# A change to a kernel

A Trainium2 kernel in raw Bass. Each change is traced through the code before it is run; then its result is given, and at the end why.

## The inputs

From the reference program:

~~~python
D_MODEL = 1024
BATCH = 1
SEQ = 256
DEPTH = 2
GRID_W = 64
RMS_EPS = 1e-6
NA_HEADS = 8
NA_HEAD_DIM = 64
NA_WIDTH = NA_HEADS * NA_HEAD_DIM
NA_KR = 8
NA_KC = 16
NA_QC = 16
NA_KCB = 2 * NA_QC
NA_NCB = GRID_W // NA_QC
FN_GROUPS = 8
FN_GROUP_DIM = 64
FN_WIDTH = FN_GROUPS * FN_GROUP_DIM
EVEN_IN = 3 * NA_WIDTH + FN_WIDTH
EVEN_MIX = NA_WIDTH + FN_WIDTH
ML_HEADS = 8
ML_QK_DIM = 64
ML_V_DIM = 128
ML_QK_WIDTH = ML_HEADS * ML_QK_DIM
ML_WIDTH = ML_HEADS * ML_V_DIM
ML_CHUNK = 64
ODD_IN = 2 * ML_QK_WIDTH + 2 * ML_WIDTH + 4 * ML_HEADS
MOE_GROUPS = 4
MOE_EXPERTS_PER_GROUP = 8
MOE_EXPERTS = MOE_GROUPS * MOE_EXPERTS_PER_GROUP
MOE_TOP_K = 2
MOE_FF = 512
MOE_BLOCK = 256
N_EVEN = (DEPTH + 1) // 2
N_ODD = DEPTH // 2
kernel_name = 'hybrid_natten_fnet_mlstm_hmoe_encoder'
_drawn_inputs = setup_inputs
def setup_inputs(seed: int = 0) -> dict:
    key = jax.random.key(seed)
    ks = jax.random.split(key, 21)
    nrm = lambda k, shape, scale: scale * jax.random.normal(k, shape, jnp.float32)
    gate_base = jnp.asarray([0.0, 3.0, 0.0, 3.0], jnp.float32)[None, :, None]
    od_gate_bias = (gate_base + nrm(ks[9], (N_ODD, 4, ML_HEADS), 0.1)).reshape(N_ODD, 4 * ML_HEADS)
    return {
        'x': nrm(ks[0], (BATCH, SEQ, D_MODEL), 1.0),
        'ev_norm': 1.0 + nrm(ks[1], (N_EVEN, D_MODEL), 0.05),
        'ev_w_in': nrm(ks[2], (N_EVEN, D_MODEL, EVEN_IN), D_MODEL ** -0.5),
        'ev_q_gain': 1.0 + nrm(ks[3], (N_EVEN, NA_HEAD_DIM), 0.05),
        'ev_k_gain': 1.0 + nrm(ks[4], (N_EVEN, NA_HEAD_DIM), 0.05),
        'ev_rel_bias': nrm(ks[5], (N_EVEN, NA_HEADS, 2 * NA_KR - 1, 2 * NA_KC - 1), 0.1),
        'ev_w_out': nrm(ks[6], (N_EVEN, EVEN_MIX, D_MODEL), EVEN_MIX ** -0.5),
        'od_norm': 1.0 + nrm(ks[7], (N_ODD, D_MODEL), 0.05),
        'od_w_in': nrm(ks[8], (N_ODD, D_MODEL, ODD_IN), D_MODEL ** -0.5),
        'od_gate_bias': od_gate_bias,
        'od_h_gain': 1.0 + nrm(ks[10], (N_ODD, ML_WIDTH), 0.05),
        'od_w_out': nrm(ks[11], (N_ODD, ML_WIDTH, D_MODEL), ML_WIDTH ** -0.5),
        'moe_norm': 1.0 + nrm(ks[12], (DEPTH, D_MODEL), 0.05),
        'moe_w_rg': nrm(ks[13], (DEPTH, D_MODEL, MOE_GROUPS), D_MODEL ** -0.5),
        'moe_b_rg': nrm(ks[14], (DEPTH, MOE_GROUPS), 0.01),
        'moe_w_re': nrm(ks[15], (DEPTH, D_MODEL, MOE_EXPERTS), D_MODEL ** -0.5),
        'moe_b_re': nrm(ks[16], (DEPTH, MOE_EXPERTS), 0.01),
        'moe_w_gate': nrm(ks[17], (DEPTH, MOE_EXPERTS, D_MODEL, MOE_FF), D_MODEL ** -0.5),
        'moe_w_up': nrm(ks[18], (DEPTH, MOE_EXPERTS, D_MODEL, MOE_FF), D_MODEL ** -0.5),
        'moe_w_down': nrm(ks[19], (DEPTH, MOE_EXPERTS, MOE_FF, D_MODEL), MOE_FF ** -0.5),
    }
def setup_inputs(seed=0):
    import zlib
    import numpy as np
    out = dict(_drawn_inputs(seed))
    spreads = {}
    factors = {}
    for name, (base, spread) in spreads.items():
        noise = np.random.default_rng([zlib.crc32(name.encode()), seed]).standard_normal(out[name].shape)
        drawn = base * np.exp(spread * noise) if base else spread * noise
        out[name] = jnp.asarray(drawn.astype(out[name].dtype))
    for name, factor in factors.items():
        out[name] = (out[name] * factor).astype(out[name].dtype)
    return out
~~~

## The kernel

This version passes the check below. Parts that the changes do not touch are left out, as marked.

~~~python
from contextlib import ExitStack
import numpy as np
import concourse.bass as bass
from concourse import mybir
P = 128
F32 = mybir.dt.float32
I32 = mybir.dt.int32
ALU = mybir.AluOpType
ACT = mybir.ActivationFunctionType
AX = mybir.AxisListType.X
ENG = mybir.EngineType
D = 1024
T = 256
TT = T // P
DC = D // P
# ... lines 16 to 32 left out
CAP = P // QUAD
# ... lines 34 to 45 left out
C_IDENT = 0
C_TRI = C_IDENT + P
# ... lines 48 to 54 left out
C0_CH = C0_SEQ + TT * 2 * HALF
C0_MASK = C0_CH + 3 * P
C0_SIZE = C0_MASK + GRID_W
C1_MASK = 0
C1_SEL = C1_MASK + 3 * T
C1_SIZE = C1_SEL + HEADS * P
QK_SCALE = (1.0, 64 ** -0.5)
def shape_constants():
    common = np.zeros((P, C_COMMON), np.float32)
    p = np.arange(P)
    common[:, C_IDENT:C_TRI] = np.eye(P)
    common[:, C_TRI:C_ONES] = p[:, None] < p[None, :]
    common[:, C_ONES:C_SLOTID] = 1.0
    common[:, C_SLOTID:C_RANKW] = np.arange(T + CAP)
    common[:, C_RANKW:C_THR] = (EXPERTS - np.arange(EXPERTS)) / (2 * EXPERTS)
    common[:, C_THR:C_COMMON] = CAP * np.arange(1, MAX_ROUNDS + 1) + 0.5
    l0 = np.zeros((P, C0_SIZE), np.float32)
    t = np.arange(T)
    ang = 2 * np.pi * ((t[:, None] * t[None, 0:HALF]) % T) / T
    norm = 1.0 / np.sqrt(T * 64)
    seq = np.concatenate([np.cos(ang), np.sin(ang)], axis=1) * norm
    l0[:, C0_SEQ:C0_CH] = seq.reshape(TT, P, 2 * HALF).transpose(1, 0, 2).reshape(P, -1)
    c = np.arange(64)
    ang = 2 * np.pi * ((c[:, None] * c[None, :]) % 64) / 64
    for j, m in enumerate((np.cos(ang), -np.sin(ang), np.sin(ang))):
        for g in range(2):
            o = C0_CH + j * P + 64 * g
            l0[64 * g:64 * g + 64, o:o + 64] = m
    qc = GRID_W - 1 - p % GRID_W
    lo = np.clip(qc - NA_WIN // 2, 0, GRID_W - NA_WIN)
    kc = np.arange(GRID_W)
    ok = (kc[None, :] >= lo[:, None]) & (kc[None, :] < lo[:, None] + NA_WIN)
    l0[:, C0_MASK:C0_SIZE] = np.where(ok, 0.0, NEG)
    l1 = np.zeros((P, C1_SIZE), np.float32)
    s, tt = p[:, None], t[None, :]
    fw0 = np.where(tt >= s, 0.0, NEG)
    bw1 = np.where(tt <= s + P, 0.0, NEG)
    bw0 = np.where(tt[:, :P] <= s, 0.0, NEG)
    fw1 = np.where(tt[:, :P] >= s, 0.0, NEG)
    l1[:, C1_MASK:C1_SEL] = np.concatenate([fw0, bw1, bw0, fw1], axis=1)
    for h in range(HEADS):
        l1[h % 4 * 32 + h, C1_SEL + h * P:C1_SEL + (h + 1) * P] = 1.0
    return common, l0, l1
# ... lines 98 to 105 stand in the diff
    with ctx:
        def sb(name, width, dt=F32):
            return ctx.enter_context(nc.sbuf_tensor(name, [P, width], dt))
        def sem(name):
            return ctx.enter_context(nc.semaphore(name))
        mem = sb("mem", SLOTS * SLOT + AREA)
        x = sb("x", TT * D)
        g_rows = sb("g_rows", P)
        g_cols = sb("g_cols", G_ROWS)
        g_dealt = sb("g_dealt", 3 * DC)
        cst = sb("cst", C_COMMON)
        w_route = sb("w_route", 2 * DC * ROUTE + CR - ROUTE)
        b_route = sb("b_route", 2 * ROUTE)
        w_gates = sb("w_gates", DC * 32)
        b_gates = sb("b_gates", 32)
        small = sb("small", 96)
        extra_i = sb("items_i", 8, I32)
        psum = ctx.enter_context(nc.psum_tensor("psum", [P, 8, 512], F32))
        def slot(n):
            return mem[:, PLACE[n] * SLOT:(PLACE[n] + 1) * SLOT]
        def carve(at, sizes):
            views, o = {}, 0
            for name, n in sizes:
                views[name] = at[:, o:o + n]
                o += n
            assert o <= at.shape[1], o
            return views
        area = mem[:, SLOTS * SLOT:SLOTS * SLOT + AREA]
        x3 = x[:, :].rearrange("p (t d) -> p t d", t=TT)
        x_in = slot(6)[:, 0:TT * D].rearrange("p (t d) -> p t d", t=TT)
        def g_norm(n):
            return (g_cols[:, G_EV:G_EV + DC], g_dealt[:, 0:DC], g_dealt[:, 2 * DC:3 * DC], g_dealt[:, DC:2 * DC])[n]
        g_moe = (g_norm(1), g_norm(3))
        def xnT_of(n):
            at = area if n % 2 else slot(4) if n == 0 else slot(3)
            return at[:, 0:DC * T].rearrange("p (c t) -> p c t", c=DC)
        ident = cst[:, C_IDENT:C_TRI]
        tri = cst[:, C_TRI:C_ONES]
        ones = cst[:, C_ONES:C_SLOTID]
        slotid = cst[:, C_SLOTID:C_RANKW]
        rankw = cst[:, C_RANKW:C_THR]
        thr = cst[:, C_THR:C_COMMON]
        fold_r = small[:, 40:40 + ROUTE]
        def bank(b):
            return psum[:, b, :]
        def up_bank(e):
# ... lines 152 to 159 stand in the diff
        BANK_C = (4, 2, 4, 6, 4, 6)
        DENSE = {"A": (0, 1, 2, 3, 9, 10), "C": (8, 9, 10, 0, 1, 2, 7, 8)}
        RING = {"B": tuple(range(SLOTS)), "D": (4, 1, 0, 2, 3, 9, 6, 10, 5, 7, 8)}
        landed = [sem(f"landed_{n}") for n in range(SLOTS)]
        used = {ph: sem(f"used_{ph}") for ph in "ABD"}
        total, arrived = [0] * SLOTS, {}
        for ph, n_loads in (("A", n_a), ("B", PIECES), ("C", n_c), ("D", PIECES)):
            for j in range(n_loads):
                if ph in RING and j // 3 == LOOP_AT:
                    continue
                n = DENSE[ph][j] if ph in DENSE else RING[ph][j % SLOTS]
                total[n] += 32 if ph in RING and j == SLOTS else 16
                arrived[ph, j] = (landed[n], total[n])
        def dense_slot(ph, j):
            return slot(DENSE[ph][j])
        def piece_slot(ph, n):
            return slot(RING[ph][n % SLOTS])
        def place(e):
            return e if e < LOOP_AT else e + 1
        def dense_source(ph, j):
            w_in, w_out, order = ((a["ev_w_in"], a["ev_w_out"], range(4)) if ph == "A"
                                  else (a["od_w_in"], a["od_w_out"], ORDER_C))
            w, b = (w_in, order[j]) if j < len(order) else (w_out, j - len(order))
            rows = "(p c) n -> p c n" if ph == "C" and j < len(order) else "(c p) n -> p c n"
            return w[0, :, b * 512:(b + 1) * 512].rearrange(rows, p=P)
        s_load = {n: sem(f"loaded_{n}") for n in
                  ("x", "x_low", "ident", "cst", "lc0", "lc1", "bias", "qkgain", "gains", "gmoe", "route", "gates")}
        s_first = [sem(f"landed_A_first_part_{k}") for k in range(3)]
        s_hd = sem("two_rows_of_last_down_landed")
        s_h3 = sem("third_row_of_last_down_landed")
        s_gh = {ph: sem(f"half_of_first_gate_used_{ph}") for ph in "BD"}
        s_warm = sem("warm_tile_ready")
        s_gr = sem("gains_in_psum")
        s_gc = sem("gains_copied")
        s_x = sem("x_ready")
        s_xd = sem("x_dealt")
        s_ssq = sem("squares_summed")
        s_ms = sem("mean_square_ready")
        s_rt = sem("root_ready")
        s_rs = sem("inv_rms_ready")
        s_xTp = sem("xnT_in_psum")
        s_xTv = sem("xnT_copied")
        s_xTa = sem("xnT_copied_act")
# ... lines 203 to 332 left out
        xc_lo = [xnT_of(2)[:, 0:DC // 2, t * P:(t + 1) * P] for t in range(TT)]
        xc_hi = [xnT_of(2)[:, DC // 2:DC, t * P:(t + 1) * P] for t in range(TT)]
# ... lines 335 to 359 left out
        def acc(g):
            return bank(g).rearrange("p (t n) -> p t n", t=TT), x3[:, :, g * COLS:(g + 1) * COLS]
        def x_by_rows(g):
            q = COLS // DC
            return x3.rearrange("p t (c q) -> p t q c", c=DC)[:, :, g * q:(g + 1) * q, :]
# ... lines 365 to 370 left out
        def _(sp):
            sp.dma_start(ident, a["c_common"][:, C_IDENT:C_TRI]).then_inc(s_load["ident"], 16)
# ... lines 373 to 419 left out
            for n in range(PIECES):
# ... lines 421 to 433 left out
                elif n == 6:
                    sp.wait_ge(s_ssq, 2)
                    sp.wait_ge(s_xTp, 4)
# ... lines 437 to 491 left out
        def _(pool):
# ... lines 493 to 496 left out
            for t in range(TT):
                pool.tensor_copy(x3[:, t].rearrange("p (c q) -> p c q", c=DC),
# ... lines 499 to 550 left out
        def _(act):
# ... lines 552 to 557 left out
            def norm(n):
                for t in range(TT):
# ... lines 560 to 563 left out
                    nc.scalar.activation(SQ[n][:, t * D:(t + 1) * D], (x3 if n else x_in)[:, t], ACT.Square,
# ... lines 565 to 568 left out
            def norm_by_tiles(n):
                act.wait_ge(s_load["gmoe"], 32)
                for t in range(TT):
                    act.wait_ge(s_x, TT * n - 1 + t)
                    nc.scalar.activation(SQ[n][:, t * SQ_STEP:t * SQ_STEP + D], x3[:, t], ACT.Square,
                                         accum_out=small[:, 8 + t:9 + t]).then_inc(s_ssq, 1)
                    act.wait_ge(s_xTp, TURNS_BEFORE[n] + 4 * t + 4)
                    nc.scalar.copy(xnT_of(n)[:, 6:8, t * P:(t + 1) * P],
# ... lines 577 to 631 left out
            for k, name in enumerate(("ev_q_gain", "ev_k_gain")):
                for half in range(2):
                    act.dma_start(small[64 * half:64 * half + 64, k:k + 1],
# ... lines 635 to 729 left out
            def h_squares(h):
                act.wait_ge(s_hb, 2 * (h + 1))
                for t in range(TT):
                    o = (h % 4 * TT + t) * P
                    nc.scalar.activation(C["squares"][:, o:o + P], h_c[:, t, h * ML_DV:(h + 1) * ML_DV],
                                         ACT.Square, accum_out=C["st"][:, 64 + 8 * t + h:65 + 8 * t + h]).then_inc(s_hsq, 1)
            def h_roots(h):
                act.wait_ge(s_hms, h + 1)
                nc.scalar.activation(h_stats(80, h), h_stats(80, h), ACT.Sqrt).then_inc(s_hrt, 1)
            def copy_hT(h):
                act.wait_ge(s_hTp, h + 1)
                nc.scalar.activation(mixT_c[:, h, :], bank(2 + h % 2)[:, 0:T], ACT.Copy,
                                     scale=g_cols[:, G_HEADS + h:G_HEADS + h + 1]).then_inc(s_hTa, 1)
            for h in range(HEADS):
                if h == 1:
                    sigmoid(1, 12)
                if h == 3:
                    copy_hT(0)
                forward(h)
                if h:
                    h_roots(h - 1)
                h_squares(h)
                if h == 3:
                    copy_hT(1)
                elif h > 3:
                    copy_hT(h - 2)
            h_roots(HEADS - 1)
            copy_hT(HEADS - 2)
            copy_hT(HEADS - 1)
            moe("D", 1)
            for g in (1, 3):
                act.wait_ge(ms[1]["final_a"], 2 * TT + g // 2 + 1)
                act.dma_start(out[0].rearrange("(t p) d -> p t d", p=P)[:, :, g * COLS:(g + 1) * COLS],
                              acc(g)[1]).then_inc(s_out, 16)
            act.wait_ge(s_out, 64)
        @block.vector
        def _(dve):
            V = nc.vector
            chain = [0]
            def join(n):
                chain[0] += n
                dve.wait_ge(dvc, chain[0])
            def link(ins):
# ... lines 773 to 783 stand in the diff
                if n == 0:
                    for c in range(DC):
                        dve.wait_ge(s_xTp, c // 4 + 1)
                        V.tensor_scalar(xnT_of(0)[:, c, 0:P], bank(c // 4)[:, c % 4 * P:(c % 4 + 1) * P], g_norm(0)[:, c:c + 1],
                                        None, ALU.mult).then_inc(s_xTv, 1)
                    for k in range(2):
                        dve.wait_ge(s_xTp, TT + k + 1)
                        V.tensor_tensor(xnT_of(0)[:, 4 * k:4 * k + 4, P:T], bank(2 + k).rearrange("p (c t) -> p c t", c=4),
# ... lines 792 to 804 stand in the diff
            def inv_rms(t):
                return small[:, 14 + t:15 + t]
            def root(t):
                return small[:, 12 + t:13 + t]
            def inv_square(t):
                return small[:, 16 + t:17 + t]
            def add_out(ph, nb, t):
                q = 512 // DC
                dve.wait_ge(s_proj[ph], 2 * t + nb + 1)
                dst = x3[:, t].rearrange("p (c q) -> p c q", c=DC)[:, :, nb * q:(nb + 1) * q]
                V.tensor_tensor(dst, dst, bank(4 + 2 * nb + t).rearrange("p (q c) -> p c q", c=DC),
                                ALU.add).then_inc(dvc, 1)
                join(1)
                if nb:
                    dve.sem_inc(s_x, 1)
            def moe(ph, l):
                s = ms[l]
                st = M["st"]
                n = 2 * l + 1
                lg = L3[:, :, 0:GROUPS]
                gm = st[:, 8:10]
                gmb = gm.unsqueeze(2).broadcast_to([P, TT, GROUPS])
                ge = st[:, 0:8].rearrange("p (t g) -> p t g", t=TT)
                w = [M["work"][:, j * 64:(j + 1) * 64] for j in range(8)]
                w4 = [v.rearrange("p (t g e) -> p t g e", t=TT, g=GROUPS) for v in w]
                w3 = [v.rearrange("p (t e) -> p t e", t=TT) for v in w]
                g1 = w[7][:, 0:8].rearrange("p (t g) -> p t g", t=TT)
                g2 = w[1][:, 0:8].rearrange("p (t g) -> p t g", t=TT)
                oh = [M["oh"][:, j * 64:(j + 1) * 64].rearrange("p (t e) -> p t e", t=TT) for j in range(2)]
                m3 = M["mask"].rearrange("p (t e) -> p t e", t=TT)
                best = [M["work"][:, 8 * j:8 * j + 8] for j in range(4)]
                key = M["work"][:, 16:32].rearrange("p (t k) -> p t k", t=TT)
                def copy_tile(t):
                    for p in range(3):
                        dve.wait_ge(s_xTp, TURNS_BEFORE[n] + 4 * t + p + 1)
                        V.tensor_copy(xnT_of(n)[:, 2 * p:2 * p + 2, t * P:(t + 1) * P],
                                      bank(p).rearrange("p (c t) -> p c t", c=2)[:, :, t * P:(t + 1) * P]).then_inc(s_xTv, 1)
                def mean_square(t):
                    dve.wait_ge(s_ssq, 2 * n + t + 1)
                    V.tensor_scalar(small[:, 10 + t:11 + t], small[:, 8 + t:9 + t], 1.0 / D, EPS, ALU.mult, ALU.add).then_inc(s_ms, 1)
                def copy_parts(t):
                    dve.wait_ge(s_lp, TT * l + t + 1)
                    V.tensor_copy(parts_m, bank(6)[:, t * P:(t + 1) * P]).then_inc(s_lpc, 1)
# ... lines 848 to 908 left out
                def select(q):
                    for t in range(TT):
                        for k in range(QUAD):
# ... lines 912 to 914 left out
                            ins = V.tensor_scalar(Ss_m[:, t, k], slotid[:, 0:CAP], rk3[:, t, e:e + 1], inv_rms(t),
                                                  ALU.is_equal, ALU.mult)
                            if e in (QUAD * q + QUAD - 1, STATIC - 1):
                                ins.then_inc(s["sel"], 1)
# ... lines 919 to 1000 left out
            dve.wait_ge(s_load["ident"], 16)
            V.tensor_tensor(fold_r, ident[:, 0:ROUTE], ident[:, CR:CR + ROUTE], ALU.add).then_inc(s_gc, 1)
            dve.wait_ge(s_gc, 1)
            norm(0)
            x1 = [xnT_of(0)[:, 0:DC // 2, t * P:(t + 1) * P] for t in range(TT)]
            x2 = [xnT_of(0)[:, DC // 2:DC, t * P:(t + 1) * P] for t in range(TT)]
            dve.wait_ge(s_xTv, DC + 2)
# ... lines 1008 to 1089 left out
                src = mbank(6 + c).rearrange("p (c t) -> p c t", c=2)
                dst = mixT_a[:, HP + 2 * c:HP + 2 * c + 2]
                V.tensor_copy(dst[:, :, 0:HALF], src[:, :, 0:HALF])
                V.tensor_copy(dst[:, :, HALF:T][:, :, ::-1], src[:, :, HALF:T]).then_inc(s_f2c, 1)
            row_max(0)
            row_max(1)
            inv_sum(0)
            row_max(2)
            inv_sum(1)
            row_max(3)
            row_max(4)
            inv_sum(2)
            copy_f2(0)
            row_max(5)
            inv_sum(3)
            copy_f2(1)
            row_max(6)
            inv_sum(4)
            row_max(7)
            copy_o(0)
            inv_sum(5)
            copy_o(1)
            inv_sum(6)
            inv_sum(7)
            copy_o(2)
            copy_o(3)
            moe("B", 0)
            norm(2)
            st = C["st"]
            def qk_sum(b, t, b_, add, n):
                dve.wait_ge(s_pp, 7 + n)
                V.scalar_tensor_tensor(qkT_c[:, 4 * b:4 * b + 4, t * P:(t + 1) * P], bank(b_).rearrange("p (c t) -> p c t", c=4),
                                       QK_SCALE[b], qkT_c[:, 4 * b:4 * b + 4, add * P:(add + 1) * P],
                                       ALU.mult, ALU.add).then_inc(s_cd, 1)
            def og_sum(t, k, b_, add, n):
                dve.wait_ge(s_pp, 14 + n)
                V.scalar_tensor_tensor(og[:, t, k * 512:(k + 1) * 512], bank(b_), inv_rms(t), add,
                                       ALU.mult, ALU.add).then_inc(s_cd, 1)
            def v_sum(t, k, b_, add, n):
                dve.wait_ge(s_pp, 14 + n)
                V.scalar_tensor_tensor(ve[:, t, 4 * k:4 * k + 4, 0:ML_DV], bank(b_).rearrange("p (h e) -> p h e", h=4),
                                       inv_square(t), ve[:, add[0], 4 * add[1]:4 * add[1] + 4, 0:ML_DV],
                                       ALU.mult, ALU.add).then_inc(s_cd, 1)
# ... lines 1133 to 1139 stand in the diff
            dve.wait_ge(s_cx, 2)
            V.tensor_tensor(XC[3], xc_hi[0], XC[1], ALU.subtract).then_inc(s_cx, 1)
            V.tensor_tensor(XC[2], xc_lo[0], xc_lo[1], ALU.subtract).then_inc(s_cx, 1)
            dve.wait_ge(*arrived["C", 1])
            V.tensor_tensor(TC3, w_k[:, hi], w_k[:, lo], ALU.subtract).then_inc(s_ts, 1)
            dve.wait_ge(s_ts, 5)
            dve.wait_ge(*arrived["C", 0])
            V.tensor_tensor(w_k[:, lo], TC3, w_q[:, lo], ALU.add).then_inc(s_ts, 1)
            dve.wait_ge(s_gp, 1)
            V.tensor_copy(C["parts"], mbank(7)[:, 0:T]).then_inc(s_gpc, 1)
            dve.wait_ge(s_r1, 4)
            qk_sum(0, 0, 1, 1, 2)
            dve.wait_ge(s_ts, 6)
            V.tensor_tensor(w_q[:, hi], w_q[:, hi], w_k[:, lo], ALU.subtract).then_inc(s_ts, 1)
            qk_sum(1, 1, 7, 0, 4)
            dve.wait_ge(s_gt, 1)
            dve.wait_ge(s_load["gates"], 32)
            for t in range(TT):
                V.scalar_tensor_tensor(gtok[:, t], mbank(6)[:, t * 32:(t + 1) * 32], inv_rms(t), b_gates[:, :],
                                       ALU.mult, ALU.add).then_inc(dvc, 1)
            join(2)
            f4 = gtok.rearrange("p t (d k h) -> p t d k h", d=2, k=2)
            for t in range(TT):
                f = f4[:, t, :, 1, :]
                V.scalar_tensor_tensor(gw[:, 0, t], f, -1.0, f, ALU.mult, ALU.max).then_inc(dvc, 1)
                V.tensor_scalar(gw[:, 2, t], f, 0.0, None, ALU.min).then_inc(dvc, 1)
            join(4)
            dve.sem_inc(s_gab, 1)
            for t in range(TT):
                V.tensor_copy(ve[:, t, :, ML_DV:VE], inv_rms(t).unsqueeze(2).broadcast_to([P, HEADS, 1])).then_inc(s_gtk, 1)
            qk_sum(0, 1, 5, 1, 5)
            V.tensor_tensor(w_q[:, lo], w_k[:, hi], w_k[:, lo], ALU.subtract).then_inc(s_ts, 1)
            dve.wait_ge(s_gex, 1)
            V.tensor_scalar(gw[:, 1], gw[:, 1], 1.0, None, ALU.add).then_inc(s_gp1, 1)
            dve.wait_ge(s_gln, 1)
            for t in range(TT):
                V.tensor_tensor(f4[:, t, :, 1, :], gw[:, 2, t], gw[:, 1, t], ALU.subtract).then_inc(dvc, 1)
            join(2)
            for t in range(TT):
                V.tensor_copy(g4_c[:, t, :, :, 0:HEADS], gtok[:, t].rearrange("p (j h) -> p j h", j=4).unsqueeze(2)
                              .broadcast_to([P, 4, 4, HEADS])).then_inc(s_gtk, 1)
            qk_sum(1, 0, 6, 0, 3)
            dve.wait_ge(s_cd, 3)
# ... lines 1183 to 1269 left out
            dve.wait_ge(s_r1, 8)
            v_sum(0, 0, 1, (0, 1), 7)
            dve.wait_ge(s_cg, 3)
            V.tensor_tensor(w_v0[:, hi], w_v0[:, hi], w_v1[:, lo], ALU.subtract).then_inc(s_ts, 1)
            v_sum(1, 0, 2, (1, 0), 8)
            v_sum(0, 1, 2, (0, 1), 8)
            weigh(0)
            dve.wait_ge(s_cd, 14)
            v_sum(1, 1, 3, (1, 0), 9)
            weigh(1)
            weigh(2)
            weigh(3)
            v_sum(1, 0, 3, (1, 0), 10)
            og_sum(1, 1, 2, og[:, 1, 512:1024], 11)
            for h in range(HEADS):
                if h == 1:
                    dve.wait_ge(s_cd, 10)
                    og_sum(0, 1, 2, og[:, 0, 512:1024], 12)
                elif h == 2:
                    v_sum(1, 1, 3, (1, 1), 13)
                elif h == 3:
                    v_sum(0, 1, 3, (0, 1), 14)
                inv_den(h)
                if h:
                    h_mean_squares(h - 1)
                both_ways(h)
                if h:
                    h_normed(h - 1)
                if h in (1, 2):
                    weigh(2 * h + 2)
                    weigh(2 * h + 3)
            h_mean_squares(HEADS - 1)
            h_normed(HEADS - 1)
            moe("D", 1)
        @block.tensor
        def _(pe):
            def mm(out_, lhsT, rhs, start=True, stop=True):
                return nc.tensor.matmul(out_, lhsT, rhs, start=start, stop=stop)
            def two_chunks_T(to, p, src):
                for c in range(2):
                    for t in range(TT):
                        k = 2 * p + c
# ... lines 1312 to 1326 stand in the diff
                w = dense_slot(ph, j).rearrange("p (c n) -> p c n", c=DC)
                for t in range(TT):
                    for c in range(DC):
                        if t == 0 and chunk0 is not None:
                            pe.wait_ge(chunk_sem, chunk0 + c + 1)
                        if midway is not None and t == 0 and c == DC // 2:
                            midway()
                        last = mm(bank(b0 + t), lhs[:, c, t * P:(t + 1) * P], w[:, c, :], c == 0, c == DC - 1)
                last.then_inc(used[ph], 1)
            def first_x_T(t):
                pe.wait_ge(s_load["x_low" if t else "x"], 16)
                for c in range(DC):
                    ins = nc.tensor.transpose(bank(2 * t + c // 4)[:, c % 4 * P:(c % 4 + 1) * P],
                                              x_in[:, t, c * P:(c + 1) * P], ident)
                    if c % 4 == 3:
                        ins.then_inc(s_xTp, 1)
            def first_block(b0):
                w = dense_slot("A", 0).rearrange("p (c n) -> p c n", c=DC)
                first_x_T(0)
                for t in range(TT):
                    for c in range(DC):
                        if t == 0:
                            pe.wait_ge(s_xTv, c + 1)
                            if c % 2 == 0:
                                pe.wait_ge(*((s_first[c // 2], 16) if c < 6 else arrived["A", 0]))
                        elif c % 4 == 0:
                            pe.wait_ge(s_xTv, DC + c // 4 + 1)
                        last = mm(bank(b0 + t), xnT_of(0)[:, c, t * P:(t + 1) * P], w[:, c, :], c == 0, c == DC - 1)
                        if t == 0 and c == 4:
                            first_x_T(1)
                last.then_inc(used["A"], 1)
            def logit_parts(l, t):
                n = 2 * l + 1
                pe.wait_ge(s_rw, 2)
                pe.wait_ge(s_gc, 2)
                for c in range(DC):
                    if c == 6:
                        pe.wait_ge(s_xTa, n - 1 + t + 1)
                    elif c % 2 == 0:
                        pe.wait_ge(s_xTv, COPIES_BEFORE[n] + 3 * t + c // 2 + 1)
                    o = c % 2 * CR
                    w = w_route[:, (l * DC + c) * ROUTE:(l * DC + c) * ROUTE + CR]
                    last = mm(bank(6)[o:o + CR, t * P:(t + 1) * P], w, xnT_of(1)[:, c, t * P:(t + 1) * P], c < 2, c >= DC - 2)
# ... lines 1370 to 1379 left out
            def moe(ph, l):
                s = ms[l]
                x_T_tile(2 * l + 1, 1)
# ... lines 1383 to 1386 left out
                x_runs = x3.rearrange("p t (c q) -> p t c q", c=DC)
                def x_to_sum(g):
                    return mm(bank(g).rearrange("p (t q c) -> p t c q", t=TT, c=DC), ident,
                              x_runs[:, :, :, g * q_g:(g + 1) * q_g])
                def half_to_sum(g, t):
                    return nc.tensor.matmul(bank(g)[:, t * COLS:(t + 1) * COLS].rearrange("p (q c) -> p c q", c=DC), ident,
                                            x_runs[:, t, :, g * q_g:(g + 1) * q_g], start=t == 0, stop=True, skip_group_check=True)
                def gather_first(t):
                    pe.wait_ge(s["sel"], TT * QUADS * l + t + 1)
                    for half in (1, 0):
                        for c in range(4):
                            last = nc.tensor.matmul(bank(6 + half)[:, c * P:(c + 1) * P],
                                                    x3[:, t, (4 * half + c) * P:(4 * half + c + 1) * P],
# ... lines 1400 to 1414 left out
                def gather(out_, c, rhs):
                    for t in range(TT):
                        last = mm(out_, x3[:, t, c * P:(c + 1) * P], rhs[t], t == 0, t == TT - 1)
# ... lines 1418 to 1448 left out
                def gates_T():
                    for t in range(TT):
                        last = nc.tensor.transpose(bank(6)[:, t * P:(t + 1) * P],
                                                   M["Gs"][:, t * P:(t + 1) * P], ident)
# ... lines 1453 to 1462 left out
                def gather_quad(q):
                    pe.wait_ge(s["sel"], TT * (QUADS * l + q + 1))
                    for half in (1, 0):
                        if half == 0:
                            pe.wait_ge(s["gtc"], STATIC * l + QUAD * q)
                        for c in range(4 * half, 4 * half + 4):
                            last = gather(bank(6 + half)[:, c % 4 * P:(c % 4 + 1) * P], c,
# ... lines 1470 to 1535 left out
            pe.wait_ge(s_load["ident"], 16)
            pe.wait_ge(s_load["gains"], 32)
            nc.tensor.transpose(mbank(3)[:, 0:G_ROWS], g_rows[0:G_ROWS, :], ident[0:G_ROWS, 0:G_ROWS]).then_inc(s_gr, 1)
            first_block(4)
            dense_block("A", 1, xnT_of(0), 6)
            pe.wait_ge(s_gc, 1)
            pe.wait_ge(s_xTv, DC + 2)
            x_lo = [xnT_of(0)[:, 0:DC // 2, t * P:(t + 1) * P] for t in range(TT)]
            x_hi = [xnT_of(0)[:, DC // 2:DC, t * P:(t + 1) * P] for t in range(TT)]
# ... lines 1545 to 1612 left out
            def probs_T(h):
# ... lines 1614 to 1616 left out
                for kt in range(TT):
                    for qt in range(TT):
                        last = nc.tensor.transpose(mbank(4 + h % 2)[:, kt * T + qt * P:kt * T + (qt + 1) * P],
                                                   P_a[:, h % 4, qt, kt * P:(kt + 1) * P], ident)
# ... lines 1621 to 1630 left out
                return last
            fourier = tuple(range(HP, DC))
            scores(0)
            seq_dft(0)
            seq_dft(1)
            scores(1)
            seq_dft(2)
            seq_dft(3)
            scores(2)
            probs_T(0)
            channel_dft(0)
            channel_dft(1)
            probs_T(1)
            scores(3)
            channel_dft(2)
            channel_dft(3)
            probs_T(2)
            probs_T(3)
            times_v(0)
            out_rows(0, 0, fourier)
            probs_T(4)
            out_rows(0, 1, fourier)
            probs_T(5)
            times_v(1)
            out_rows(1, 0, fourier)
            probs_T(6)
            times_v(2)
            out_rows(1, 1, fourier)
            probs_T(7)
            pe.wait_ge(s_o, HP - 1)
            out_rows(0, 0, range(HP - 1))
            out_rows(1, 0, range(HP - 1))
            times_v(HP - 1)
            out_rows(0, 1, range(HP - 2))
            pe.wait_ge(s_o, HP)
            out_rows(0, 0, (HP - 1,)).then_inc(s_proj["A"], 1)
            out_rows(1, 0, (HP - 1,)).then_inc(s_proj["A"], 1)
            out_rows(0, 1, (HP - 2,))
            x_T_tile(1, 0)
            out_rows(0, 1, (HP - 1,)).then_inc(s_proj["A"], 1)
            logit_parts(0, 0)
            out_rows(1, 1, (0,))
            fold_parts(0, 0)
# ... lines 1674 to 1680 stand in the diff
                w = ws.rearrange("p (c n) -> p c n", c=DC // 2)
                for c in chunks:
                    for k in range(4):
                        last = nc.tensor.matmul(bank(b_)[:, k * P:(k + 1) * P], w[:, c, k * P:(k + 1) * P], xs[:, c, :],
                                                start=first and c == 0 and k == 0, stop=True, skip_group_check=True)
                return last
            pe.wait_ge(*arrived["C", 0])
            for half, w_half, x_half in ((0, w_q[:, lo], xc_lo[0]), (1, w_q[:, hi], xc_hi[0])):
# ... lines 1689 to 1695 stand in the diff
            last.then_inc(s_gp, 1)
            def add_gate_parts():
                pe.wait_ge(s_gpc, 1)
                for t in range(TT):
                    last = mm(mbank(6)[:, t * 32:(t + 1) * 32], C["parts"][:, t * P:(t + 1) * P], C["fold"])
                last.then_inc(s_gt, 1)
            pe.wait_ge(*arrived["C", 1])
            pe.wait_ge(s_cx, 4)
            turned(6, w_k[:, hi], XC[3], True).then_inc(s_pp, 1)
            add_gate_parts()
            pe.wait_ge(s_ts, 5)
            turned(7, TC3, XC[2], True).then_inc(s_pp, 1)
            pe.wait_ge(s_ts, 6)
            turned(5, w_k[:, lo], XC[1], True).then_inc(s_pp, 1)
            pe.wait_ge(s_ts, 7)
            pe.wait_ge(s_cd, 2)
            turned(7, w_q[:, hi], xc_hi[1], False).then_inc(s_pp, 1)
            pe.wait_ge(s_ts, 8)
            pe.wait_ge(s_cd, 3)
            turned(5, w_q[:, lo], XC[0], False).then_inc(s_pp, 1)
            pe.wait_ge(s_gtk, 4)
            for j in range(4):
                for t in range(TT):
                    last = nc.tensor.transpose(mbank(6 + j // 2)[:, (j % 2) * T + t * P:(j % 2) * T + (t + 1) * P],
                                               C["g4"][:, (t * 4 + j) * P:(t * 4 + j + 1) * P], ident)
                if j % 2:
                    last.then_inc(s_gTp, 1)
            pe.wait_ge(s_r1, 4)
            pe.wait_ge(s_cd, 1)
            pe.wait_ge(*arrived["C", 2])
            product(0, xc_lo[0], w_g0[:, lo], True).then_inc(s_pp, 1)
            product(1, xc_hi[0], w_g0[:, hi], True).then_inc(s_pp, 1)
            pe.wait_ge(s_cx, 4)
            pe.wait_ge(s_r1, 6)
            pe.wait_ge(s_ts, 10)
            product(0, XC[1], w_g1[:, lo], True).then_inc(s_pp, 1)
            def ml_scores(p):
                if p >= 2:
                    pe.wait_ge(s_ws, 4 * (p - 1))
                for st_ in range(TT):
                    for h in (2 * p, 2 * p + 1):
                        r = slice(64 * (h % 2), 64 * (h % 2) + 64)
                        last = mm(mbank(h % 4)[:, st_ * T:(st_ + 1) * T], qkT_c[r, 4 + p, st_ * P:(st_ + 1) * P],
# ... lines 1739 to 1748 left out
            for k, src in enumerate((a_c, E_c)):
                for d in range(2):
                    for t in range(TT):
                        o = ((k * 2 + d) * TT + t) * 8
                        last = nc.tensor.transpose(mbank(6)[:, o:o + 8], src[0:8, d, t * P:(t + 1) * P], ident[0:8, 0:8])
# ... lines 1754 to 1789 left out
                mm(fb[:, 0:VE], w[:, 0:P], v[0])
                mm(fb[:, VE:2 * VE], w[:, P:T], v[0], True, False)
                mm(fb[:, VE:2 * VE], w[:, 2 * T + P:3 * T], v[1], False, True)
                mm(bb[:, 0:VE], w[:, 2 * T:2 * T + P], v[0], True, False)
                mm(bb[:, 0:VE], w[:, T:T + P], v[1], False, True)
                mm(bb[:, VE:2 * VE], w[:, T + P:2 * T], v[1]).then_inc(s_nu, 1)
            def head_T(h):
                pe.wait_ge(s_hn, 2 * (h + 1))
                if h < 2:
                    pe.wait_ge(s_cd, 21)
                else:
                    pe.wait_ge(s_hTa, h - 1)
                for t in range(TT):
                    last = nc.tensor.transpose(bank(2 + h % 2)[:, t * P:(t + 1) * P],
                                               h_c[:, t, h * ML_DV:(h + 1) * ML_DV], ident)
                last.then_inc(s_hTp, 1)
            def project(h, t, blocks=range(2)):
                if h == 0 and t == 0:
                    pe.wait_ge(*arrived["C", 6])
                    pe.wait_ge(*arrived["C", 7])
                    pe.wait_ge(s_ws, 2 * HEADS)
                pe.wait_ge(s_hTa, h + 1)
                for nb in blocks:
                    w = dense_slot("C", 6 + nb).rearrange("p (c n) -> p c n", c=DC)
                    last = mm(bank(4 + 2 * nb + t), mixT_c[:, h, t * P:(t + 1) * P], w[:, h, :], h == 0, h == HEADS - 1)
                    if h == HEADS - 1:
                        last.then_inc(s_proj["C"], 1)
            pe.wait_ge(s_cg, 1)
            pe.wait_ge(s_cd, 15)
            product(2, XC[0], w_g1[:, lo], True).then_inc(s_pp, 1)
            numerators(0)
            pe.wait_ge(s_cd, 18)
            product(2, XC[3], w_g1[:, hi], False).then_inc(s_pp, 1)
            numerators(1)
            ml_scores(2)
            pe.wait_ge(s_cg, 4)
            pe.wait_ge(s_cd, 17)
            product(3, XC[0], w_v1[:, lo], True).then_inc(s_pp, 1)
            numerators(2)
            ml_scores(3)
            pe.wait_ge(s_cd, 20)
            product(3, XC[3], w_v1[:, hi], False).then_inc(s_pp, 1)
            numerators(3)
# ... lines 1833 to 1840 stand in the diff
            head_T(6)
            project(5, 0)
            project(1, 1, (0,))
            head_T(7)
            project(6, 0)
            project(7, 0)
            project(2, 1, (0,))
            x_T_tile(3, 0)
            project(3, 1, (0,))
            project(4, 1, (0,))
            logit_parts(1, 0)
            project(5, 1, (0,))
            fold_parts(1, 0)
            project(6, 1, (0,))
            project(7, 1, (0,))
            for h in range(3):
                project(h, 1, (1,))
            first_rank(1)
            for h in range(3, HEADS):
                project(h, 1, (1,))
            moe("D", 1)
_INS = ['x', 'ev_norm', 'ev_w_in', 'ev_q_gain', 'ev_k_gain', 'ev_rel_bias', 'ev_w_out',
        'od_norm', 'od_w_in', 'od_gate_bias', 'od_h_gain', 'od_w_out',
        'moe_norm', 'moe_w_rg', 'moe_b_rg', 'moe_w_re', 'moe_b_re', 'moe_w_gate', 'moe_w_up', 'moe_w_down']
def kernel(**inputs):
    import numpy as _np
    import concourse.bacc as _bacc
    from concourse import mybir as _mybir
    from concourse.bass_utils import run_bass_kernel_spmd as _run
    nc = _bacc.Bacc("TRN2", target_bir_lowering=False, num_devices=1)
    arrays, args = {}, {}
    given = {name: _np.ascontiguousarray(inputs[name]) for name in _INS}
    given.update(zip(("c_common", "c_layer0", "c_layer1"), shape_constants()))
    for name, arr in given.items():
        arrays[f"in_{name}"] = arr
        args[name] = nc.dram_tensor(f"in_{name}", arr.shape, _mybir.dt.from_np(arr.dtype), kind="ExternalInput").ap()
    out = nc.dram_tensor("out_0", (1, T, D), _mybir.dt.float32, kind="ExternalOutput").ap()
    build(nc, args, out)
    r = _run(nc, [arrays], core_ids=[0])
    return r.results[0]["out_0"]
~~~

## The check

Each version is built for the chip and then run in the instruction-level simulator with its race detector on. The run must end, and the outputs must be finite and agree with the reference within bounds. A version can fail by a data race, a semaphore race, a deadlock, NaN or inf, wrong values, a read of memory that it has not written, or a refusal by the build. The simulator fills memory that was never written with NaN and refuses most reads of bytes that still belong to an earlier tile.

## Change 1, to the kernel above

~~~diff
--- before.py
+++ after.py
@@ -98,8 +98,8 @@
 AREA = 4128
 SQ_STEP = D + 32
 NORMS_BEFORE = (0, 1, 3, 4)
-TURNS_BEFORE = (0, 4, 12, 16)
-COPIES_BEFORE = (0, 10, 16, 24)
+TURNS_BEFORE = (0, 4, 12, 20)
+COPIES_BEFORE = (0, 10, 16, 32)
 PLACE = (0, 1, 2, 3, 4, 5, 8, 9, 6, 10, 7)
 def build(nc, a, out):
     ctx = ExitStack()
@@ -152,8 +152,11 @@
             return 7 if e == STATIC - 1 else 4
         def mbank(b):
             return psum[:, (b + 4) % 8, :]
-        def xT_bank(n, p):
-            return bank(p + 4 if n == 2 else p)
+        def turned_to(n, t, c):
+            if n == 2:
+                return bank(4 + 2 * t + c // 4)[:, c % 4 * P:(c % 4 + 1) * P]
+            o = (c % 2 * TT + t) * P
+            return bank(c // 2)[:, o:o + P]
         n_a = 4 + 2
         n_c = 6 + 2
         ORDER_C = (0, 1, 4, 5, 2, 3)
@@ -773,11 +776,11 @@
                 ins.then_inc(dvc, 1)
                 join(1)
             def norm(n):
-                def copy_bank(p):
-                    dve.wait_ge(s_xTp, TURNS_BEFORE[n] + p + 1)
+                def copy_bank(p, t):
+                    dve.wait_ge(s_xTp, TURNS_BEFORE[n] + 4 * t + p + 1)
                     for k in range(2):
                         c = 2 * p + k
-                        V.tensor_scalar(xnT_of(n)[:, c, :], xT_bank(n, p)[:, k * T:(k + 1) * T], g_norm(n)[:, c:c + 1],
+                        V.tensor_scalar(xnT_of(n)[:, c, t * P:(t + 1) * P], turned_to(n, t, c), g_norm(n)[:, c:c + 1],
                                         None, ALU.mult).then_inc(s_xTv, 1)
                 if n == 2:
                     dve.wait_ge(s_load["gmoe"], 32)
@@ -792,13 +795,13 @@
                                         g_norm(0)[:, 4 * k:4 * k + 4].unsqueeze(2).broadcast_to([P, 4, P]),
                                         ALU.mult).then_inc(s_xTv, 1)
                 else:
-                    copy_bank(0)
-                    copy_bank(1)
+                    for p in range(4):
+                        copy_bank(p, 0)
                 dve.wait_ge(s_ssq, 2 * (n + 1))
                 V.tensor_scalar(small[:, 10:12], small[:, 8:10], 1.0 / D, EPS, ALU.mult, ALU.add).then_inc(s_ms, 1)
                 if n == 2:
-                    copy_bank(2)
-                    copy_bank(3)
+                    for p in range(4):
+                        copy_bank(p, 1)
                 dve.wait_ge(s_rt, NORMS_BEFORE[n] + 1)
                 V.reciprocal(small[:, 14:16], small[:, 12:14]).then_inc(s_rs, 1)
                 dve.wait_ge(s_rs, NORMS_BEFORE[n] + 1)
@@ -1133,7 +1136,7 @@
             V.reduce_sum(C["fold"], ident.rearrange("p (g n) -> p n g", g=4), AX)
             V.tensor_tensor(small[:, 16:18], small[:, 14:16], small[:, 14:16], ALU.mult).then_inc(s_r2, 1)
             link(V.memset(C["g4"], 0.0))
-            dve.wait_ge(s_xTv, COPIES_BEFORE[2] + DC)
+            dve.wait_ge(s_xTv, COPIES_BEFORE[2] + 2 * DC)
             V.tensor_tensor(XC[0], xc_lo[1], xc_hi[1], ALU.add).then_inc(s_cx, 1)
             dve.wait_ge(s_cx, 1)
             V.tensor_tensor(XC[1], XC[0], xc_lo[0], ALU.subtract).then_inc(s_cx, 1)
@@ -1312,15 +1315,11 @@
                         last = nc.tensor.transpose(to[:, (2 * c + t) * P:(2 * c + t + 1) * P],
                                                    src[:, t, k * P:(k + 1) * P], ident)
                 return last
-            def x_T(n):
-                for t in range(TT):
-                    x_T_tile(n, t, n % 2 or t)
-            def x_T_tile(n, t, tell=True):
+            def x_T_tile(n, t):
                 pe.wait_ge(s_x, TT * n - 1 + t)
                 for c in range(DC):
-                    o = (c % 2 * TT + t) * P
-                    ins = nc.tensor.transpose(xT_bank(n, c // 2)[:, o:o + P], x3[:, t, c * P:(c + 1) * P], ident)
-                    if tell and c % 2:
+                    ins = nc.tensor.transpose(turned_to(n, t, c), x3[:, t, c * P:(c + 1) * P], ident)
+                    if c % 2:
                         ins.then_inc(s_xTp, 1)
             def dense_block(ph, j, lhs, b0, chunk0=None, chunk_sem=s_xTv, midway=None):
                 pe.wait_ge(*arrived[ph, j])
@@ -1674,7 +1673,7 @@
             out_rows(1, 1, range(1, HP - 1))
             out_rows(1, 1, (HP - 1,)).then_inc(s_proj["A"], 1)
             moe("B", 0)
-            x_T(2)
+            x_T_tile(2, 0)
             pe.wait_ge(s_load["gates"], 32)
             wg = w_gates[:, :].rearrange("p (c n) -> p c n", c=DC)
             def turned(b_, ws, xs, first, chunks=range(DC // 2)):
@@ -1689,7 +1688,10 @@
                 for c in range(DC // 2):
                     pe.wait_ge(s_xTv, COPIES_BEFORE[2] + half * 4 + c + 1)
                     last = turned(half, w_half, x_half, True, (c,))
+                    if half == 0 and c == 0:
+                        x_T_tile(2, 1)
                 last.then_inc(s_pp, 1)
+            pe.wait_ge(s_xTv, COPIES_BEFORE[2] + 2 * DC)
             for c in range(DC):
                 o = c % 4 * 32
                 last = mm(mbank(7)[o:o + 32, 0:T], wg[:, c, :], xnT_of(2)[:, c, :], c < 4, c >= 4)
@@ -1833,8 +1835,8 @@
             head_T(0)
             head_T(1)
             for h in range(4, HEADS):
+                project(h - 4, 0)
                 numerators(h)
-                project(h - 4, 0)
                 head_T(h - 2)
             project(4, 0)
             project(0, 1, (0,))
~~~

### Trace

1. Hunks in order.
   - `TURNS_BEFORE[3]` goes 16→20 and `COPIES_BEFORE[3]` goes 24→32 (`s_xTp`, `s_xTv`).
   - `xT_bank` becomes `turned_to(n, t, c)`. For n=2 it gives banks 4+2t+c//4.
   - `copy_bank(p, t)` copies one tile's two chunks, and `norm(2)` calls it 4+4 times.
   - The DVE wait before `XC[0]` becomes `COPIES_BEFORE[2] + 2 * DC`.
   - `x_T_tile` loses `tell` and increments `s_xTp` on every odd c.
   - PE runs `x_T_tile(2, 0)` first, and `x_T_tile(2, 1)` after the first `turned` chunk. A new wait on `s_xTv` precedes the gate matmuls.
   - `project(h - 4, 0)` moves ahead of `numerators(h)`.

2. Counts of `s_xTp`. `first_x_T` gives 2 per tile, so 4. n=1 gives 8, reaching 12. n=2 formerly gave 4 (only t=1 told) and now gives 8, reaching 20. The table (0, 4, 12, 20) agrees. n=3 then starts at 20, and `norm_by_tiles` waits 20+4t+4 = 24 and 28, as it should.

3. Counts of `s_xTv`. n=0 gives DC+2 = 10. n=1 gives 3 per tile, reaching 16. n=2 gives 8 `copy_bank` calls of 2, so 16, reaching 32. The table agrees. For n=2, t=0 occupies 17..24 in order c=0..7 and t=1 occupies 25..32. `turned(0, ...)` waits 16+0+c+1 = 17..20 and `turned(1, ...)` waits 21..24. Both read only tile 0 through `xc_lo[0]` and `xc_hi[0]`, so the data they need is present. The gate matmul reads both tiles and waits 32. `XC[0]` reads tile 1 and waits 32.

4. Layout. Writer and reader both call `turned_to`. At t=0, chunks 0..3 are bank 4 columns 0, 128, 256, 384, and chunks 4..7 are bank 5. At t=1 the banks are 6 and 7. No two chunks overlap. For odd n the address is bank c//2 at (c%2*2+t)*128, exactly the old one, and `copy_tile` still finds its values. Values are sound.

5. Earlier PSUM owners. Does `turned(0, ..., (0,))` now enter bank 0 with only `s_x` ≥ 3 awaited on PE? It also waits `s_xTv` ≥ 17, an increment that DVE makes in `norm(2)`, after all its own `moe("B", 0)` instructions. DVE is strict FIFO, so its reads of bank 0 are behind it. The ACT groups appear to be g = 1, 3 from the `final_a` waits, and banks 1 and 3 are written only after `x_T_tile(2, 1)` has waited for `s_x` ≥ 4. The lines of the final adds are left out, so which engine reads bank 0 is not shown beyond this. Banks 4..7 were already entered at `s_x` ≥ 3 before; now 6 and 7 wait longer.

6. SBUF destination. `xnT_of(2)` lies in `slot(3)`. The first DVE copy waits `s_xTp` ≥ 13, raised by a PE instruction behind all of PE's `moe("B", 0)`. Matmuls complete in program order, so no PE read of the slot remains.

7. Can the interleaving deadlock? `copy_bank(0, 1)` needs 17, from `x_T_tile(2, 1)`. That needs `s_xTv` ≥ 17 (the first tile-0 copy, already issued), `arrived["C", 0]`, the gates load and `s_x` ≥ 4. No printed line makes those loads depend on tile 1's copies. The lines that issue them are left out.

8. Moved `project`. `project(0, 0)` needs `s_ws` ≥ 16, meaning all weighs. `weigh(6)` and `weigh(7)` occur in DVE trip h=2, which needs `numerators(2)` and `ml_scores(3)`, both issued earlier. `project(1, 0)`, before `numerators(5)`, needs `s_hTa` ≥ 2. `copy_hT(1)` follows ACT's `h_squares(3)`, which needs `numerators(3)`: issued. Last trip: `project(3, 0)` before `numerators(7)` needs `copy_hT(3)`, which follows `h_squares(5)` and thus `numerators(5)`: issued. No cycle. Its banks 4 and 6 stay open through later `numerators` calls in the old order too. The bank choice inside `numerators` is left out.

9. PE writes against DVE reads inside one n=2 tile. PE executes the following for t=0:
   - c=0 → bank 4, columns 0:128.
   - c=1 → bank 4, columns 128:256, then `s_xTp` becomes 13 by `if c % 2: ins.then_inc(s_xTp, 1)`.
   - c=2 → bank 4, columns 256:384, and c=3 → columns 384:512, with no wait between.

   DVE's `copy_bank(0, 0)` waits `TURNS_BEFORE[2] + 0 + 0 + 1` = 13 and then reads bank 4 columns 0:256 over all 128 partitions. Does anything keep c=2 and c=3 apart from that read? PE has no wait inside the c loop, and DVE's wait of 13 covers only c=0 and 1. Nothing orders them. The bytes are disjoint, but the Trainium skill's PSUM page says a TensorE write and a VectorE read in one bank × quadrant collide even at disjoint columns, and that the guard must be by bank.

10. Do the other pairs repeat it? c=5 raises 15, and `copy_bank(2, 0)` reads bank 5 while c=6 and 7 go to bank 5. For t=1, c=1 raises 17, and `copy_bank(0, 1)` reads bank 6 while c=2 and 3 write bank 6. The same holds in bank 7. In tile 0 DVE may be late, still finishing `moe("B", 0)`. For tile 1, DVE works through seven more copies while PE does four matmuls and then the transposes, so the two streams arrive near each other, with no order either way.

11. The former layout had one bank per pair (`xT_bank(n, c // 2)`), with the increment only at t=1, so PE left a bank before DVE entered it. `first_x_T`, which does pack four chunks per bank, increments at `c % 4 == 3`. The new n=2 layout takes that packing but keeps the two-chunk increment.

12. Between tiles the banks are separate: DVE on 4 and 5 while PE writes 6 and 7 is clean. Gate matmuls go to bank 3 and `turned` to banks 0 and 1, also clean. Later `turned(6, ...)` waits `s_cx` ≥ 4, behind `s_xTv` ≥ 32, so all copies are past.

13. Weighing: counts, addresses, waits for values and the moved projection all hold. One fault stands: unordered PE writes and DVE reads in the same bank in banks 4..7 during layer 1's norm. Values would be right where disjoint bytes do not matter, so a check by bytes alone would let it through; a check by bank reports it. The forecast is a PSUM bank conflict, counted as a data race.

Verdict before the run: it fails with a data race (chance of passing: 39 in 100).

### Result

The version failed with a data race.

~~~text
PsumBankConflict: PSUM bank conflict (core 0): DVE READ(psum) and the earlier PE WRITE(psum) both use PSUM bank 4, partitions 0-31, and nothing orders them: the earlier instruction is PE instruction #2327 and engine DVE is only synchronized with PE instructions through #2325.
Prior Instruction I-5889 :  PE Matmult out=[dt.float32@psum_set+2432:[[4096, 128], [1, 128]]] in=[dt.float32@cst_set:[[712, 128], [1, 128]], dt.float32@x_set+384:[[2048, 128], [1, 128]]] start_tensor_calc=True stop_tensor_calc=True is_transpose=True tile_size=(128, 128) tile_position=(0, 0)  update:S[xnT_in_psum]++1
Current Instruction I-2174 : DVE TensorScalarPtr wait:S[xnT_in_psum]>=13 out=[dt.float32@mem_set+12288:[[49184, 128], [1, 128]]] in=[dt.float32@psum_set+2048:[[4096, 128], [1, 128]], dt.float32@g_dealt_set+16:[[24, 128], [1, 1]]] op0=AluOpType.mult reverse0=False op1=AluOpType.bypass reverse1=False apply_transpose=False is_tensor_scalar_addr=False is_scalar_tensor_tensor=False is_tensor_tensor_scan=False negate_second_output=False  update:S[xnT_copied]++1
~~~

## Trying a fix

Steps 9 and 10 found it: PE #2327 is chunk 3 (2432 = bank 4, column 384), and DVE's wait for 13 covers only #2325, chunk 1. Each copy must wait for its bank's fourth transpose; mending `copy_bank`'s wait covers banks 4 to 7 and keeps the counts.

~~~diff
--- before.py
+++ after.py
@@ -778,5 +778,5 @@
             def norm(n):
                 def copy_bank(p, t):
-                    dve.wait_ge(s_xTp, TURNS_BEFORE[n] + 4 * t + p + 1)
+                    dve.wait_ge(s_xTp, TURNS_BEFORE[n] + 4 * t + 2 * (p // 2) + 2)
                     for k in range(2):
                         c = 2 * p + k
~~~

The waits become 14, 14, 16, 16 for tile 0 and 18, 18, 20, 20 for tile 1, each the last transpose into the bank read. PE has no wait inside a tile, so no new cycle arises, and both tables keep their totals. What remains is a second fault behind the first: bank 0 entered before `s_x` reaches 4, or the moved `project` against left-out lines of `numerators`. Both look likely sound. Chance of passing: 80 in 100.

The patched version passed the check.

The pass confirms that waiting for a bank's fourth transpose orders its copies behind every write of that tile to the bank; the patched version was not run on a chip. It cures the fault and gives up only the overlap of a bank's first copies with its second pair of transposes. Raising `s_xTp` at `c % 4 == 3`, with every wait on it recounted, should also order them; that was not run. The forecast's "likely sound" for bank 0 and `numerators` rested on left-out lines.

## Why change 1 failed

The deciding rule stands in the message and in the Trainium skill's PSUM page: engines must be ordered by bank and quadrant, even at disjoint columns. Before the change each pair of chunks had its own bank and only tile 1 raised the semaphore, so the `p + 1` wait was enough. On a chip (not run), accesses that coincide would raise `PSUM_COLLISION` and could return wrong data to the reader.

The trace in hindsight. The forecast was right, and step 9 decided it. Recounted, step 10's counts 15 and 17 for banks 5 and 6 hold too, and step 11 rightly names the old protection. The message settles only bank 4; the pairs in banks 5 to 7 follow from the same code and were not reported. Steps 5, 7 and 8 rested partly on left-out lines: the final adds, the loads, and the banks and waits inside `numerators`. The patched version's pass clears those for the simulator only.

To carry over. When a change packs more transposes into one PSUM bank or adds semaphore increments between them, check that every write to a bank and quadrant that another engine reads is ordered against that read, also where the columns differ: either the reader's wait covers the write, or the write waits until the read is done.
